# A change to a kernel

A Trainium2 kernel in Tile for eight cores. Each change is traced through the code before it is run; then its result is given, and at the end why.

## The inputs

From the reference program:

~~~python
D_MODEL = 1024
BATCH = 1
SEQ = 256
DEPTH = 2
CHUNK = 64
N_MIXERS = 2
NORM_EPS = 1e-6
ATTN_HEADS = 16
ATTN_KV_HEADS = 4
ATTN_HEAD_DIM = 64
ATTN_GROUP = ATTN_HEADS // ATTN_KV_HEADS
ATTN_WINDOW = 128
WINDOW_CHUNKS = ATTN_WINDOW // CHUNK
ROPE_THETA = 10000.0
ATTN_IN_DIM = (ATTN_HEADS + 2 * ATTN_KV_HEADS) * ATTN_HEAD_DIM
HGRN_HEADS = 8
HGRN_KEY_DIM = D_MODEL // HGRN_HEADS
HGRN_VAL_DIM = D_MODEL // HGRN_HEADS
HGRN_IN_DIM = 4 * D_MODEL
PEER_HEADS = 8
PEER_N_KEYS = 128
PEER_N_EXPERTS = PEER_N_KEYS * PEER_N_KEYS
PEER_TOPK = 16
PEER_QUERY_DIM = 256
PEER_HALF = PEER_QUERY_DIM // 2
PEER_BLOCK = 128
N_ATTN_LAYERS = (DEPTH + N_MIXERS - 1) // N_MIXERS
N_HGRN_LAYERS = DEPTH // N_MIXERS
kernel_name = "hybrid_swa_hgrn2_peer_trunk"
_drawn_inputs = setup_float32
def setup_float32(seed: int = 0) -> dict:
    key = jax.random.key(0)
    ks = jax.random.split(key, 16)
    f32 = jnp.float32
    nrm = lambda k, shape, scale: jax.random.normal(k, shape, f32) * scale
    return {
        'x': nrm(ks[0], (BATCH, SEQ, D_MODEL), 1.0),
        'mixer_norm': 1.0 + nrm(ks[1], (DEPTH, D_MODEL), 0.01),
        'attn_w_in': nrm(ks[2], (N_ATTN_LAYERS, D_MODEL, ATTN_IN_DIM), D_MODEL ** -0.5),
        'attn_sinks': nrm(ks[3], (N_ATTN_LAYERS, ATTN_HEADS), 0.5),
        'attn_w_out': nrm(ks[4], (N_ATTN_LAYERS, ATTN_HEADS * ATTN_HEAD_DIM, D_MODEL), (ATTN_HEADS * ATTN_HEAD_DIM) ** -0.5),
        'hgrn_w_in': nrm(ks[5], (N_HGRN_LAYERS, D_MODEL, HGRN_IN_DIM), D_MODEL ** -0.5),
        'hgrn_lb_raw': nrm(ks[6], (N_HGRN_LAYERS, HGRN_HEADS * HGRN_KEY_DIM), 0.5),
        'hgrn_out_norm': 1.0 + nrm(ks[7], (N_HGRN_LAYERS, HGRN_VAL_DIM), 0.01),
        'hgrn_w_out': nrm(ks[8], (N_HGRN_LAYERS, D_MODEL, D_MODEL), D_MODEL ** -0.5),
        'ffn_norm': 1.0 + nrm(ks[9], (DEPTH, D_MODEL), 0.01),
        'peer_w_q': nrm(ks[10], (DEPTH, D_MODEL, PEER_HEADS * PEER_QUERY_DIM), D_MODEL ** -0.5),
        'peer_sub_keys': nrm(ks[11], (DEPTH, PEER_HEADS, 2, PEER_N_KEYS, PEER_HALF), PEER_HALF ** -0.5),
        'peer_u': nrm(ks[12], (DEPTH, PEER_N_EXPERTS, D_MODEL), D_MODEL ** -0.5),
        'peer_v': nrm(ks[13], (DEPTH, PEER_N_EXPERTS, D_MODEL), D_MODEL ** -0.5),
        'final_norm': 1.0 + nrm(ks[14], (D_MODEL,), 0.01),
    }
def setup_float32(seed=0):
    import zlib
    import numpy as np
    out = dict(_drawn_inputs(seed))
    spreads = {}
    factors = {'mixer_norm': 6.552,
     'attn_sinks': 8.0,
     'hgrn_out_norm': 42.442,
     'ffn_norm': 25.16,
     'peer_sub_keys': 2.669,
     'peer_u': 2.932,
     'final_norm': 33.047}
    for name, (base, spread) in spreads.items():
        noise = np.random.default_rng([zlib.crc32(name.encode()), seed]).standard_normal(out[name].shape)
        drawn = base * np.exp(spread * noise) if base else spread * noise
        out[name] = __import__('jax').numpy.asarray(drawn.astype(out[name].dtype))
    for name, factor in factors.items():
        out[name] = (out[name] * factor).astype(out[name].dtype)
    return out
def setup_inputs():
    return {k: jnp.asarray(v).astype(jnp.bfloat16) for k, v in setup_float32(0).items()}
~~~

## The kernel

This version passes the check below. Parts that the changes do not touch are left out, as marked.

~~~python
import numpy as np
import ml_dtypes
from concourse import mybir
import concourse.bass as bass
BF = mybir.dt.bfloat16
F32 = mybir.dt.float32
U16 = mybir.dt.uint16
U32 = mybir.dt.uint32
AF = mybir.ActivationFunctionType
OP = mybir.AluOpType
AX = mybir.AxisListType
RG = [list(range(8))]
NEG = -1.0e30
LNEXP = "natural_log_exp_and_others"
def input_shard_spec():
    e = ("core_a", "core_b", "hbm")
    return {"peer_u": (None, e, None), "peer_v": (None, e, None)}
def _tables():
    p = np.arange(128)
    bf = ml_dtypes.bfloat16
    ident = np.eye(128)
    iota = np.broadcast_to(np.arange(128)[None, :], (128, 128))
# ... lines 23 to 41 left out
    for l in range(7):
        n = 1 << l
        same = (s >> (l + 1)) == (t >> (l + 1))
        first = ((t >> l) & 1) == 0
        mid = (t >> (l + 1) << (l + 1)) + n
        d.append(same & np.where(first, (s > t) & (s < mid), (s >= mid) & (s <= t)))
    cd = np.stack(d + [s > t, d[6], s <= t], 1).reshape(128, 10 * 128).astype(bf)
    return np.ascontiguousarray(cb), np.ascontiguousarray(cf), np.ascontiguousarray(cm), np.ascontiguousarray(cd)
def kernel(tc, ins, outs):
    nc = tc.nc
    out = outs[0]
    pid = nc.partition_id()
    V, S, G, T, Y = nc.vector, nc.scalar, nc.gpsimd, nc.tensor, nc.sync
    cbn, cfn, cmn, cdn = _tables()
# ... lines 56 to 58 left out
    cd_d = nc.inline_tensor(cdn, name="tab_span")
    def exchange(dst, src, **kw):
        with tc.collective(replica_groups=RG, shared_outs=[dst], sems=1) as cc:
            (recv,) = cc.sems
            n = cc.remote_dma_broadcast_einops(dst, src, remote_sem=recv, **kw)
            cc.wait_inc(recv, n, acquire=[dst])
    def a2a(dst, src):
        exchange(dst, src, rearrange="R p S f -> S p R f")
    def gather(dst, src):
        exchange(dst, src, repeat="R p f -> S p R f")
    from contextlib import ExitStack
    ENG = {mybir.EngineType.PE, mybir.EngineType.Activation, mybir.EngineType.DVE}
    es = ExitStack()
    pp = es.enter_context(tc.sbuf_pool(name="pp", bufs=1))
    ps = es.enter_context(tc.psum_pool(name="ps", bufs=6))
    pt = es.enter_context(tc.psum_pool(name="pt", bufs=2))
    def bank(shape, dt=F32):
        return ps.tile(shape, dt, name="bank", tag="bank")
    cb = pp.tile([128, 676], BF, name="cb")
    cf = pp.tile([128, 384], F32, name="cf")
    cm = pp.tile([128, 8, 128], U16, name="cm")
    cd = pp.tile([128, 10, 128], BF, name="cd")
    gr = pp.tile([41, 128], BF, name="gr")
    gT = pp.tile([128, 41], F32, name="gT")
    eps = pp.tile([128, 1], F32, name="eps")
    identb = cb[:, 0:128]
    iota = cb[:, 128:256]
    grid = cb[:, 256:512].rearrange("p (i k) -> p i k", i=16)
    stack = cb[:, 512:544]
    blk = cb[:, 544:548]
    onesb = cb[:, 548:676]
    identf = cf[:, 0:128]
    cosT = cf[:, 128:256].rearrange("p (j f) -> p j f", j=2)
    sinT = cf[:, 256:384].rearrange("p (j f) -> p j f", j=2)
    V.memset(eps[:], 1e-6)
    S.preload_act_table_set(LNEXP)
    wo = pp.tile([128, 8, 1024], BF, name="wo0", tag="wo")
    wh = pp.tile([128, 8, 4, 128], BF, name="wh")
    h = pp.tile([128, 8, 32], F32, name="h")
    kT = pp.tile([128, 2, 2, 128], BF, name="kT")
    iotaT = pp.tile([128, 128, 16], BF, name="iotaT")
    ap_ = ExitStack()
    at = ap_.enter_context(tc.sbuf_pool(name="at", bufs=1))
    xn_ = at.tile([128, 2, 1024], BF, name="xnat")
    w = at.tile([128, 8, 256], BF, name="w")
    sk = at.tile([128, 2], BF, name="sk")
    Y.dma_start(out=cb[:], in_=cb_d[:])
    xv = ins["x"][0].rearrange("(j p) d -> p j d", p=128)
    Y.dma_start(out=xn_[:, 0], in_=xv[:, 0])
    Y.dma_start(out=xn_[:, 1], in_=xv[:, 1])
    Y.dma_start(out=gr[0:16, :], in_=ins["mixer_norm"].rearrange("l (k p) -> (l k) p", p=128))
    Y.dma_start(out=gr[16:32, :], in_=ins["ffn_norm"].rearrange("l (k p) -> (l k) p", p=128))
    Y.dma_start(out=gr[32:40, :], in_=ins["final_norm"].rearrange("(k p) -> k p", p=128))
    Y.dma_start(out=gr[40:41, :], in_=ins["hgrn_out_norm"][:, :])
    wv_ = ins["attn_w_in"][0].rearrange("(k p) c -> p k c", p=128)
    kvh = pid // 2
    Y.dma_start(out=w[:, :, 0:128], in_=wv_[:, :, bass.ds(pid * 128, 128)])
    Y.dma_start(out=w[:, :, 128:192], in_=wv_[:, :, bass.ds(kvh * 64 + 1024, 64)])
    Y.dma_start(out=w[:, :, 192:256], in_=wv_[:, :, bass.ds(kvh * 64 + 1280, 64)])
    Y.dma_start(out=cf[:], in_=cf_d[:])
    Y.dma_start(out=sk[:], in_=ins["attn_sinks"][0:1, bass.ds(pid * 2, 2)].partition_broadcast(128))
    G.tensor_copy(iotaT[:], iota.unsqueeze(2).broadcast_to([128, 128, 16]))
    def gate(dst, ev):
        S.copy(dst, ev)
    def load_wq(l, ev=None):
        t = pp.tile([128, 8, 256], BF, name=f"wq{l}", tag="wq")
        if ev is not None:
            gate(t[0:1, 0, 0:1], ev)
        Y.dma_start(out=t[:], in_=ins["peer_w_q"][l].rearrange("(k p) c -> p k c", p=128)[:, :, bass.ds(pid * 256, 256)])
        return t
    def load_keys(l, ev=None):
        kn = pp.tile([128, 2, 128], BF, name="kn", tag="kn")
        if ev is not None:
            gate(kn[0:1, 0, 0:1], ev)
        Y.dma_start(out=kn[:], in_=ins["peer_sub_keys"][l, bass.ds(pid, 1)].rearrange("h c k d -> k (h c) d"))
        return kn
    def turn_keys(l, kn):
        b = pt.tile([128, 2, 128], BF, name="tb", tag="tb")
        for i in range(2):
            T.transpose(b[:, i], kn[:, i], identb)
        V.tensor_copy(kT[:, l], b[:])
    def load_wo(dst, w_, ev=None):
        wv = w_.rearrange("(k p) c -> p k c", p=128)
        for k in range(0, 8, 2):
            if ev is not None:
                gate(dst[0:1, k, 0:1], ev)
            Y.dma_start(out=dst[:, k : k + 2], in_=wv[:, k : k + 2])
    uTs, raws = {}, {}
    def load_u(l, cs, ev=None):
        uv = ins["peer_u"][l].rearrange("(e p) d -> p e d", p=128)
        for c in cs:
            raw = raws[l, c] = pp.tile([128, 2, 1024], BF, name="raw", tag="raw", bufs=4)
            if ev is not None:
                gate(raw[0:1, 0, 0:1], ev)
            Y.dma_start(out=raw[:], in_=uv[:, 2 * c : 2 * c + 2])
    def turn_u(l, es):
        if l not in uTs:
            uTs[l] = pp.tile([128, 16, 8, 128], BF, name=f"uT{l}", tag="uT")
        for e in es:
            b = pt.tile([128, 8, 128], BF, name="tb", tag="tb")
            for i in range(8):
                T.transpose(b[:, i], raws[l, e // 2][:, e % 2, i * 128 : (i + 1) * 128], identb)
            if e % 2 == 0:
                S.copy(uTs[l][:, e], b[:])
            else:
                V.tensor_copy(uTs[l][:, e], b[:])
    vts = {0: {}, 1: {}}
    def load_v(l, cs, ev=None):
        vv = ins["peer_v"][l].rearrange("(e p) d -> p e d", p=128)
        for c in cs:
            t = pp.tile([128, 2, 1024], BF, name=f"vt{l}{c}", tag="vt", bufs=11)
            if ev is not None:
                gate(t[0:1, 0, 0:1], ev)
            Y.dma_start(out=t[:], in_=vv[:, 2 * c : 2 * c + 2])
            vts[l][c] = t
    load_wo(wo, ins["attn_w_out"][0])
    gb = pt.tile([128, 41], BF, name="tb", tag="tb")
    T.transpose(gb[:], gr[:], identb[0:41, 0:41])
    V.tensor_copy(gT[:], gb[:])
    g_mix = [gT[:, 0:8], gT[:, 8:16]]
    g_ffn = [gT[:, 16:24], gT[:, 24:32]]
    g_fin = gT[:, 32:40]
    g_hg = gT[:, 40:41]
    xT = at.tile([128, 8, 256], BF, name="xT")
    for j in range(2):
        b = pt.tile([128, 8, 128], BF, name="tb", tag="tb")
        for k in range(8):
            T.transpose(b[:, k], xn_[:, j, k * 128 : (k + 1) * 128], identb)
        if j == 0:
            V.tensor_copy(xT[:, :, 0:128], b[:])
        else:
            S.copy(xT[:, :, 128:256], b[:])
    sq = at.tile([128, 1024], F32, name="sq")
    ssq = at.tile([128, 2], F32, name="ssq")
    rs = at.tile([128, 2], F32, name="rs")
    for j in range(2):
        S.activation(sq[:], xn_[:, j], AF.Square, accum_out=ssq[:, j : j + 1])
    S.activation(rs[:], ssq[:], AF.Ln, scale=1.0 / 1024, bias=eps[:])
    S.activation(rs[:], rs[:], AF.Exp, scale=-0.5)
    whi = at.tile([128, 8, 256], BF, name="whi")
    wlo = at.tile([128, 8, 256], BF, name="wlo")
    for k in range(8):
        V.tensor_scalar(whi[:, k], w[:, k], g_mix[0][:, k : k + 1], None, OP.mult)
    for k in range(8):
        V.scalar_tensor_tensor(wlo[:, k], w[:, k], g_mix[0][:, k : k + 1], whi[:, k], OP.mult, OP.subtract)
    xo = pp.tile([128, 8, 32], BF, name="xo")
    V.tensor_copy(xo[:], xT[:, :, bass.ds(pid * 32, 32)])
    qkv = bank([128, 2, 256])
    for j in range(2):
        for k in range(8):
            for i, ww in enumerate((whi, wlo)):
                T.matmul(qkv[:, j], xT[:, k, j * 128 : (j + 1) * 128], ww[:, k], start=(k == 0 and i == 0), stop=(k == 7 and i == 1))
    cosr = at.tile([128, 2, 64], F32, name="cosr")
    sinr = at.tile([128, 2, 64], F32, name="sinr")
    rsb = rs[:].unsqueeze(2).broadcast_to([128, 2, 64])
    V.tensor_tensor(cosr[:], cosT, rsb, OP.mult)
    V.tensor_tensor(sinr[:], sinT, rsb, OP.mult)
    qk4 = qkv[:, :, 0:192].rearrange("p j (h f) -> p j h f", h=3)
    A = at.tile([128, 2, 3, 64], F32, name="A")
    B = at.tile([128, 2, 3, 64], F32, name="B")
    C = at.tile([128, 2, 4, 64], F32, name="C")
    V.tensor_tensor(A[:], qk4, cosr[:].unsqueeze(2).broadcast_to([128, 2, 3, 64]), OP.mult)
    for o, i in ((0, 32), (32, 0)):
        V.tensor_tensor(B[:, :, :, o : o + 32], qk4[:, :, :, i : i + 32], sinr[:, :, o : o + 32].unsqueeze(2).broadcast_to([128, 2, 3, 32]), OP.mult)
    V.tensor_tensor(C[:, :, 0:3], A[:], B[:], OP.add)
    G.tensor_tensor(C[:, :, 3], A[:, :, 2], B[:, :, 2], OP.add)
    v32 = at.tile([128, 2, 64], F32, name="v32")
    V.tensor_tensor(v32[:], qkv[:, :, 192:256], rsb, OP.mult)
    vw = at.tile([128, 2, 2, 2, 64], BF, name="vw")
    G.memset(vw[64:128, :, 1, 0, :], 0.0)
    G.tensor_copy(vw[:, 0, 0], v32[:])
    G.tensor_tensor(vw[:, 1, 0], v32[:], vw[:, 0, 0], OP.subtract)
    for i in range(2):
        G.tensor_copy(vw[0:64, i, 1], vw[0:64, i, 0])
        G.tensor_copy(vw[64:128, i, 1, 1], vw[64:128, i, 0, 0])
    TQ = bank([128, 2, 256])
    for j in range(2):
        for g in range(2):
            T.transpose(TQ[:, g, j * 128 : (j + 1) * 128], C[:, j, 2 * g : 2 * g + 2, :].rearrange("p h f -> p (h f)"), identf)
    qh = at.tile([128, 2, 256], BF, name="qh")
    ql = at.tile([128, 2, 256], BF, name="ql")
    S.copy(qh[:], TQ[:])
    V.tensor_tensor(ql[:], TQ[:], qh[:], OP.subtract)
    nsk = at.tile([128, 2], F32, name="nsk")
    V.tensor_scalar(nsk[:], sk[:], -1.0, None, OP.mult)
    mx = at.tile([128, 2, 2], F32, name="mx")
    nm = at.tile([128, 2, 2], F32, name="nm")
    se = at.tile([128, 2, 2], F32, name="se")
    den = at.tile([128, 2, 2], F32, name="den")
    P = at.tile([128, 2, 2, 128], F32, name="P")
    PT = bank([128, 4, 128])
    for hh in range(2):
        r = slice(64 * hh, 64 * hh + 64)
        sc = bank([128, 2, 128])
        V.memset(sc[0:64, 0, 64:128], NEG)
        for c in range(4):
            j, par = c // 2, c % 2
            o = slice(64 * par, 64 * par + 64)
            cs = slice(c * 64, c * 64 + 64)
            if par:
                pieces = [(slice(0, 128), slice((c - 1) * 64, (c + 1) * 64))]
            else:
                pieces = [(slice(0, 64), cs)]
                if c:
                    pieces.append((slice(64, 128), slice((c - 1) * 64, c * 64)))
            for oc, kc in pieces:
                for i, (a, b) in enumerate(((qh, qh), (qh, ql), (ql, qh))):
                    T.matmul(sc[o, j, oc], a[r, 0, cs], b[r, 1, kc], start=(i == 0), stop=(i == 2))
        V.tensor_reduce(mx[:, hh], sc[:], AX.X, OP.max)
        V.tensor_scalar(nm[:, hh], mx[:, hh], -0.125, nsk[:, hh : hh + 1], OP.mult, OP.min)
        V.tensor_scalar(se[:, hh], nm[:, hh], nsk[:, hh : hh + 1], None, OP.subtract)
        for j in range(2):
            S.activation(P[:, hh, j], sc[:, j], AF.Exp, scale=0.125, bias=nm[:, hh, j : j + 1], accum_out=den[:, hh, j : j + 1])
    S.activation(se[:], se[:], AF.Exp)
    V.tensor_tensor(den[:], den[:], se[:], OP.add)
    V.reciprocal(den[:], den[:])
    for hh in range(2):
        for j in range(2):
            V.tensor_scalar(P[:, hh, j], P[:, hh, j], den[:, hh, j : j + 1], None, OP.mult)
            T.transpose(PT[:, hh * 2 + j], P[:, hh, j], identf)
    ph = at.tile([128, 4, 128], BF, name="ph")
    pl = at.tile([128, 4, 128], BF, name="pl")
    S.copy(ph[:], PT[:])
    V.tensor_tensor(pl[:], PT[:], ph[:], OP.subtract)
    oT = bank([128, 256])
    for hh in range(2):
        for c in range(4):
            j, par = c // 2, c % 2
            vv = vw[:, :, 1 - par, j]
            src = slice(64 * par, 64 * par + 64)
            for i, (a, b) in enumerate(((0, ph), (0, pl), (1, ph))):
                T.matmul(oT[64 * hh : 64 * hh + 64, c * 64 : c * 64 + 64], vv[:, a], b[:, hh * 2 + j, src], start=(i == 0), stop=(i == 2))
    osb = at.tile([128, 8, 32], F32, name="osb")
    V.tensor_copy(osb[:], oT[:].rearrange("p (s t) -> p s t", s=8))
    orc = pp.tile([128, 8, 32], F32, name="orc")
    a2a(orc[:], osb[:])
    ap_.close()
    turn_keys(0, load_keys(0))
    wq0 = load_wq(0)
    for c in range(8):
        load_u(0, [c])
        turn_u(0, [2 * c, 2 * c + 1])
    load_v(0, range(0, 3), orc[0:1, 0, 0:1])
    def proj_out(rc, hi_lo):
        n = 2 if hi_lo else 1
        if hi_lo:
            oh = pp.tile([128, 8, 2, 32], BF, name="oh")
            S.copy(oh[:, :, 0], rc)
            V.tensor_tensor(oh[:, :, 1], rc, oh[:, :, 0], OP.subtract)
            r = lambda k: oh[:, k].rearrange("p a t -> p (a t)")
        else:
            r = lambda k: rc[:, k]
        po = bank([128, 8, n * 32])
        for d in range(8):
            for k in range(8):
                T.matmul(po[:, d], wo_cur[0][:, k, d * 128 : (d + 1) * 128], r(k), start=(k == 0), stop=(k == 7))
        return po
    wo_cur = [wo]
    po = proj_out(orc[:], True)
    V.tensor_tensor(h[:], xo[:], po[:, :, 0:32], OP.add)
    V.tensor_tensor(h[:], h[:], po[:, :, 32:64], OP.add)
    def norm(pool, gain):
        hs = pool.tile([128, 8, 32], BF, name="hs")
        hg = pool.tile([128, 8, 32], F32, name="hg")
        rb = pool.tile([128, 32], F32, name="rb")
        S.preload_act_table_set(LNEXP)
        S.activation(hs[:], h[:], AF.Square)
        V.tensor_tensor(hg[:], h[:], gain.unsqueeze(2).broadcast_to([128, 8, 32]), OP.mult)
        ss = bank([128, 32])
        for k in range(8):
            T.matmul(ss[:], onesb, hs[:, k], start=(k == 0), stop=(k == 7))
        S.activation(rb[:], ss[:], AF.Ln, scale=1.0 / 1024, bias=eps[:])
        S.activation(rb[:], rb[:], AF.Exp, scale=-0.5)
        xf = pool.tile([128, 8, 32], F32, name="xf")
        V.tensor_tensor(xf[:], hg[:], rb[:].unsqueeze(1).broadcast_to([128, 8, 32]), OP.mult)
        return xf
    def peer(l, wqt, hook, pre=lambda: None):
        with tc.manual_schedule(engines=ENG):
            peer_body(l, wqt, hook, pre)
    def peer_body(l, wqt, hook, pre=lambda: None):
        vt = vts[l]
        with tc.sbuf_pool(name=f"pe{l}", bufs=1, reuse_waits="tile") as pe:
            am = pe.tile([128, 2, 3, 128], BF, name="am")
            V.memset(am[:], 0.0)
            xf = norm(pe, g_ffn[l])
            xb = pe.tile([128, 8, 32], BF, name="xb")
            S.copy(xb[:], xf[:])
            xa = pe.tile([128, 8, 256], BF, name="xa")
            parts = [xa]
            if l == 0:
                xlo = pe.tile([128, 8, 32], BF, name="xlo")
                V.tensor_tensor(xlo[:], xf[:], xb[:], OP.subtract)
                xl = pe.tile([128, 8, 256], BF, name="xl")
                parts.append(xl)
                with tc.collective(replica_groups=RG, shared_outs=[xa[:], xl[:]], sems=2) as cc:
                    ns = []
                    for sem, dst, src in zip(cc.sems, (xa, xl), (xb, xlo)):
                        ns.append(cc.remote_dma_broadcast_einops(dst[:], src[:].rearrange("p k t -> p (k t)"), remote_sem=sem, repeat="R p f -> S p R f"))
                    for sem, dst, n in zip(cc.sems, (xa, xl), ns):
                        cc.wait_inc(sem, n, acquire=[dst[:]])
            else:
                gather(xa[:], xb[:].rearrange("p k t -> p (k t)"))
            pre()
            uT = uTs[l]
            hook("gather", parts[-1][0:1, 0, 0:1])
            xr = xa[:].rearrange("p r (k t) -> p r k t", k=8)
            q1 = pe.tile([128, 2, 2, 8, 16], BF, name="q1")
            q2 = pe.tile([128, 2, 2, 8, 16], BF, name="q2")
# ... lines 367 to 380 left out
            act = pe.tile([128, 8, 16, 32], BF, name="act")
            def scores(hf):
                sp = bank([128, 2, 128])
                qq = (q1, q2) if l == 0 else (q1,)
                for c in range(2):
                    for i, q in enumerate(qq):
                        T.matmul(sp[:, c], q[:, c, hf].rearrange("p r t -> p (r t)"), kT[:, l, c], start=(i == 0), stop=(i == len(qq) - 1))
                ss_[hf] = pe.tile([128, 2, 128], F32, name="s", bufs=2)
                S.copy(ss_[hf][:], sp[:])
            def run(ops):
                for f in ops:
                    f()
            def weave(a, b):
                r = []
                for i in range(max(len(a), len(b))):
                    r += a[i : i + 1] + b[i : i + 1]
                return r
            def top1(hf):
                s = ss_[hf]
                v = sv[hf] = pe.tile([128, 2, 16], F32, name="sv", bufs=2)
                ix = si[hf] = pe.tile([128, 2, 16], U16, name="si", bufs=2)
                tmp = pe.tile([128, 2, 128], F32, name="tmp", bufs=2)
# ... lines 403 to 410 left out
            def top2(hf):
                v = sv[hf]
                t = lambda shape, dt, name, bufs=2: pe.tile(shape, dt, name=name, bufs=bufs)
# ... lines 414 to 420 left out
                L = t([128, 3, 16], F32, "L")
# ... lines 422 to 450 left out
            def send_lists(hf):
                lp = bank([128, 3, 128])
                for q in range(3):
                    T.matmul(lp[:, q], am[:, hf, q], identb, start=True, stop=True)
                lsb = pe.tile([128, 8, 3, 16], BF, name="lsb", bufs=2)
                S.copy(lsb[:].rearrange("p r q t -> p q r t"), lp[:].rearrange("p q (r t) -> p q r t", r=8))
                lrs[hf] = pe.tile([128, 8, 48], BF, name="lr", bufs=2)
                a2a(lrs[hf][:], lsb[:].rearrange("p r q t -> p r (q t)"))
            def onehots(hf):
# ... lines 460 to 463 left out
                ls = pe.tile([128, 3, 16], BF, name="ls", bufs=2)
                V.tensor_copy(ls[:].rearrange("p q t -> p (q t)"), lq[:])
                bc_ = lambda q: ls[:, q].unsqueeze(1).broadcast_to([128, 128, 16])
                bt = pe.tile([128, 128, 16], BF, name="bt")
                a_ = pe.tile([128, 128, 16], BF, name="a_")
# ... lines 469 to 472 left out
            def gates(hf, bt, a_):
                g = pe.tile([128, 8, 16, 16], BF, name="g")
# ... lines 475 to 484 left out
                gd = pe.tile([128, 8, 16, 16], BF, name="gd", bufs=2)
                a2a(gd[:].rearrange("p r i t -> p r (i t)"), g[:].rearrange("p s i t -> p s (i t)"))
                return gd
            def acts(*units):
                for u in units:
                    e = 2 * u
                    b = bank([128, 2, 256])
                    for i in range(2):
                        for k in range(8):
                            T.matmul(b[:, i], uT[:, e + i, k], xr[:, :, k], start=(k == 0), stop=(k == 7))
                    S.activation(act[:, :, e : e + 2].rearrange("p r e t -> p e r t"), b[:].rearrange("p e (r t) -> p e r t", r=8), AF.Gelu)
            def gated(hf, gd):
                H = pe.tile([128, 8, 16, 16], BF, name="H", bufs=2)
                V.tensor_tensor(H[:].rearrange("p r i t -> p (r i) t"), gd[:].rearrange("p r i t -> p (r i) t"), act[:, :, :, hf * 16 : hf * 16 + 16].rearrange("p r i t -> p (r i) t"), OP.mult)
                pv = pe.tile([128, 8, 8, 16], BF, name="pv")
                return H, pv
            def down(dh, H, pv):
                b = bank([128, 4, 128])
                for d in range(4):
                    col = (dh * 4 + d) * 128
                    for e in range(16):
                        T.matmul(b[:, d], vt[e // 2][:, e % 2, col : col + 128], H[:, :, e, :], start=(e == 0), stop=(e == 15))
                ov = pv[:, :, dh * 4 : dh * 4 + 4].rearrange("p s d t -> p d s t")
                iv = b[:].rearrange("p d (s t) -> p d s t", s=8)
                if dh == 0:
                    V.tensor_copy(ov, iv)
                else:
                    S.copy(ov, iv)
            def send_out(pv):
                rv = pe.tile([128, 8, 128], BF, name="rv", bufs=2)
                a2a(rv[:], pv[:].rearrange("p s d t -> p s (d t)"))
                return rv
            def add_out(hf, rv):
                sm = bank([128, 8, 16])
                for r in range(8):
                    T.matmul(sm[:], identb, rv[:, r], start=(r == 0), stop=(r == 7))
                hv = h[:, :, hf * 16 : hf * 16 + 16]
                V.tensor_tensor(hv, hv, sm[:], OP.add)
            scores(0)
            scores(1)
# ... lines 525 to 553 left out
            add_out(1, send_out(pv1))
    whv = ins["hgrn_w_in"][0].rearrange("(k p) (q c) -> p k q c", p=128, q=4)
    nxt = {}
    def load_wh(qs, ev):
        for q in qs:
            gate(wh[0:1, 0, q, 0:1], ev)
            Y.dma_start(out=wh[:, :, q], in_=whv[:, :, q, bass.ds(pid * 128, 128)])
    def hook0(name, ev):
        if name == "gather":
            load_v(0, range(3, 8), ev)
        elif name == "lists0":
            load_wh((1, 0), ev)
        elif name == "lists1":
            load_wh((3, 2), ev)
            gate(cm[0:1, 0, 0:1], ev)
            Y.dma_start(out=cm[:], in_=cm_d[:].rearrange("p (l t) -> p l t", l=8))
            gate(cd[0:1, 0, 0:1], ev)
            Y.dma_start(out=cd[:], in_=cd_d[:].rearrange("p (l t) -> p l t", l=10))
        elif name == "g0":
            nxt["wo"] = pp.tile([128, 8, 1024], BF, name="wo1", tag="wo")
            load_wo(nxt["wo"], ins["hgrn_w_out"][0], ev)
        elif name == "g1":
            load_v(1, range(0, 3), ev)
            load_u(1, range(0, 4), ev)
            nxt["kn"] = load_keys(1, ev)
            nxt["wq"] = load_wq(1, ev)
    peer(0, wq0, hook0)
    wo1 = nxt["wo"]
    wq1 = nxt["wq"]
    ms = ExitStack()
    ms.enter_context(tc.manual_schedule(engines=ENG))
    orc2 = pp.tile([128, 8, 32], BF, name="orc2")
    with tc.sbuf_pool(name="hg", bufs=1, reuse_waits="tile") as hp:
        xf = norm(hp, g_mix[1])
        xb = hp.tile([128, 8, 32], BF, name="xb")
        V.tensor_copy(xb[:], xf[:])
        xa = hp.tile([128, 8, 256], BF, name="xa")
        gather(xa[:], xb[:].rearrange("p k t -> p (k t)"))
        Sm = hp.tile([128, 2, 128], BF, name="Sm")
        V.memset(Sm[:], 0.0)
        turn_keys(1, nxt["kn"])
        turn_u(1, range(0, 4))
        xr = xa[:].rearrange("p r (k t) -> p r k t", k=8)
        pf, pq, pi, pg = [bank([128, 256]) for _ in range(4)]
        for dst, q in ((pf, 1), (pq, 0), (pi, 2), (pg, 3)):
            for k in range(8):
                T.matmul(dst[:], wh[:, k, q], xr[:, :, k], start=(k == 0), stop=(k == 7))
        ev = xa[0:1, 0, 0:1]
        load_u(1, range(4, 6), ev)
        load_v(1, range(3, 8), ev)
        f32t = lambda name: hp.tile([128, 256], F32, name=name)
        bft = lambda name: hp.tile([128, 256], BF, name=name)
        def absv(dst, src):
            S.activation(dst[:], src[:], AF.Abs)
        def softplus(dst, src):
            S.activation(dst[:], src[:], AF.Exp, scale=-1.0)
            S.activation(dst[:], dst[:], AF.Ln, bias=1.0)
        def logsig(dst, x, sp_):
            V.scalar_tensor_tensor(dst[:], x[:], 0.0, sp_[:], OP.min, OP.subtract)
        af, lf = f32t("af"), f32t("lf")
        absv(af, pf)
        softplus(af, af)
        logsig(lf, pf, af)
        lh = hp.tile([128, 2, 256], BF, name="lh")
        V.tensor_copy(lh[:, 0], lf[:])
        V.tensor_tensor(lh[:, 1], lf[:], lh[:, 0], OP.subtract)
        lt = pt.tile([128, 2, 2, 128], BF, name="tb", tag="tb")
        for i in range(2):
            for j in range(2):
                T.transpose(lt[:, i, j], lh[:, i, j * 128 : (j + 1) * 128], identb)
        lT = hp.tile([128, 2, 2, 128], BF, name="lT")
        V.tensor_copy(lT[:], lt[:])
# ... lines 626 to 636 left out
        E = hp.tile([128, 8, 256], BF, name="E")
        zq = hp.tile([128, 8, 256], BF, name="zq")
        zk = hp.tile([128, 8, 256], BF, name="zk")
        S7 = hp.tile([128, 128], BF, name="S7")
        def span(a):
            b = bank([128, 2, 2, 128])
            for j in range(2):
                m = cd[:, 8:10] if a == 3 and j == 1 else cd[:, 2 * a : 2 * a + 2]
                for i in range(2):
                    T.matmul(b[:, :, j], lT[:, i, j], m, start=(i == 0), stop=(i == 1))
            S.activation(E[:, 2 * a : 2 * a + 2].rearrange("p l t -> p (l t)"), b[:].rearrange("p l j t -> p (l j t)"), AF.Exp)
        def scaled(a):
            for z, w_ in ((zk, kb), (zq, qb)):
                V.tensor_tensor(z[:, 2 * a : 2 * a + 2], E[:, 2 * a : 2 * a + 2], w_[:].unsqueeze(1).broadcast_to([128, 2, 256]), OP.mult)
        def pairs(a):
            b = bank([128, 2, 2, 128])
            for i in range(2):
                l = 2 * a + i
                lhs = zk[:, l] if l < 7 else kb[:]
                rhs = zq[:, l] if l < 7 else qb[:]
                for j in range(2):
                    js = slice(j * 128, (j + 1) * 128)
                    T.matmul(b[:, i, j], lhs[:, js], rhs[:, js], start=True, stop=True)
            return b
        def take(a, b):
            for i in range(2):
                V.copy_predicated(Sm[:], cm[:, 2 * a + i].unsqueeze(1).broadcast_to([128, 2, 128]), b[:, i])
# ... lines 664 to 668 left out
        b3 = pairs(3)
        b7 = bank([128, 128])
        T.matmul(b7[:], zk[:, 7, 0:128], zq[:, 7, 128:256], start=True, stop=True)
        scaled(2)
        take(3, b3)
        span(0)
        b2 = pairs(2)
        S.copy(S7[:], b7[:])
        vp = pt.tile([128, 2, 128], BF, name="tb", tag="tb")
        for j in range(2):
            T.transpose(vp[:, j], vT[:, j * 128 : (j + 1) * 128], identb)
        scaled(1)
        take(2, b2)
        b1 = pairs(1)
        vb = hp.tile([128, 2, 128], BF, name="vb")
        S.copy(vb[:], vp[:])
        ag, lg = f32t("ag"), f32t("lg")
        absv(ag, pg)
# ... lines 687 to 690 left out
        logsig(lg, pg, ag)
        S.activation(lg[:], lg[:], AF.Exp)
        take(0, b0)
        o = bank([128, 256])
        T.matmul(o[:, 128:256], vb[:, 0], S7[:], start=True, stop=False)
        T.matmul(o[:, 128:256], vb[:, 1], Sm[:, 1], start=False, stop=True)
        T.matmul(o[:, 0:128], vb[:, 0], Sm[:, 0], start=True, stop=True)
        os_ = bft("os_")
        S.activation(os_[:], o[:], AF.Square)
        sgg = f32t("sgg")
        V.scalar_tensor_tensor(sgg[:], pg[:], g_hg, lg[:], OP.mult, OP.mult)
        og = f32t("og")
        V.tensor_tensor(og[:], o[:], sgg[:], OP.mult)
        ss = bank([128, 256])
        T.matmul(ss[:], onesb, os_[:], start=True, stop=True)
        rb = f32t("rb2")
        S.activation(rb[:], ss[:], AF.Ln, scale=1.0 / 128, bias=eps[:])
        S.activation(rb[:], rb[:], AF.Exp, scale=-0.5)
        ob = hp.tile([128, 8, 32], BF, name="ob")
        V.tensor_tensor(ob[:].rearrange("p s t -> p (s t)"), og[:], rb[:], OP.mult)
        a2a(orc2[:], ob[:])
        turn_u(1, range(4, 8))
        load_u(1, range(6, 8))
    wo_cur[0] = wo1
    po = proj_out(orc2[:], False)
    V.tensor_tensor(h[:], h[:], po[:], OP.add)
    ms.close()
    peer(1, wq1, lambda name, ev: None, pre=lambda: turn_u(1, range(8, 16)))
    with tc.sbuf_pool(name="fin", bufs=1, reuse_waits="tile") as fp:
        xf = norm(fp, g_fin)
        yb = fp.tile([128, 8, 32], BF, name="yb")
        V.tensor_copy(yb[:], xf[:])
        yt = pt.tile([32, 8, 128], BF, name="tb", tag="tb")
        for k in range(8):
            T.transpose(yt[:, k], yb[:, k], identb)
        ys = fp.tile([32, 1024], BF, name="ys")
        V.tensor_copy(ys[:], yt[:].rearrange("p k d -> p (k d)"))
        ya = fp.tile([32, 8, 1024], BF, name="ya")
        gather(ya[:], ys[:])
        Y.dma_start(out=out[0].rearrange("(r t) d -> t r d", r=8), in_=ya[:])
    es.close()
~~~

## The check

Each version is built for the chip and then run in the instruction-level simulator with its race detector on. The run must end, and the outputs must be finite and agree with the reference within bounds. A version can fail by a data race, a semaphore race, a deadlock, NaN or inf, wrong values, a read of memory that it has not written, or a refusal by the build. The simulator fills memory that was never written with NaN and refuses most reads of bytes that still belong to an earlier tile. Tile gives a tile its slot at its first write; tiles of one tag take their slots in the order in which the code first writes them, while other ready work may be reordered; a deadlock over slots is found when the kernel is built. The race detector takes semaphore waits and drains, with what follows from them, as order. Queue order serves between TensorE's matmuls and transposes, except in the row-tile case below; on another engine it does not order a compute instruction's write after an earlier compute instruction's read, whatever the distance. It also counts as data races, when nothing orders them, two engines on one PSUM bank and 32-partition quadrant, reads included; two matmuls from different row tiles of one tiling mode into one bank and quadrant; and two Pool instructions in which different Q7 cores both read or both write the same 16 partitions, the cores being counted from each operand's start partition. A wait on an engine's compute instruction covers its earlier compute instructions. Most reads of SBUF or PSUM bytes last written under another tensor's name are refused, padding included.

## Change 1, to the kernel above

~~~diff
--- before.py
+++ after.py
@@ -90,8 +90,11 @@
     identf = cf[:, 0:128]
     cosT = cf[:, 128:256].rearrange("p (j f) -> p j f", j=2)
     sinT = cf[:, 256:384].rearrange("p (j f) -> p j f", j=2)
+    ms0 = ExitStack()
+    ms0.enter_context(tc.manual_schedule(engines=ENG))
+    zz = pp.tile([128, 512], BF, name="zz")
+    V.memset(zz[:], 0.0)
     V.memset(eps[:], 1e-6)
-    S.preload_act_table_set(LNEXP)
     wo = pp.tile([128, 8, 1024], BF, name="wo0", tag="wo")
     wh = pp.tile([128, 8, 4, 128], BF, name="wh")
     h = pp.tile([128, 8, 32], F32, name="h")
@@ -102,19 +105,21 @@
     xn_ = at.tile([128, 2, 1024], BF, name="xnat")
     w = at.tile([128, 8, 256], BF, name="w")
     sk = at.tile([128, 2], BF, name="sk")
+    xv = ins["x"][0].rearrange("(j p) d -> p j d", p=128)
+    S.dma_start(out=xn_[:, 0], in_=xv[:, 0])
+    S.dma_start(out=xn_[:, 1], in_=xv[:, 1])
+    S.preload_act_table_set(LNEXP)
     Y.dma_start(out=cb[:], in_=cb_d[:])
-    xv = ins["x"][0].rearrange("(j p) d -> p j d", p=128)
-    Y.dma_start(out=xn_[:, 0], in_=xv[:, 0])
-    Y.dma_start(out=xn_[:, 1], in_=xv[:, 1])
     Y.dma_start(out=gr[0:16, :], in_=ins["mixer_norm"].rearrange("l (k p) -> (l k) p", p=128))
     Y.dma_start(out=gr[16:32, :], in_=ins["ffn_norm"].rearrange("l (k p) -> (l k) p", p=128))
     Y.dma_start(out=gr[32:40, :], in_=ins["final_norm"].rearrange("(k p) -> k p", p=128))
     Y.dma_start(out=gr[40:41, :], in_=ins["hgrn_out_norm"][:, :])
     wv_ = ins["attn_w_in"][0].rearrange("(k p) c -> p k c", p=128)
     kvh = pid // 2
-    Y.dma_start(out=w[:, :, 0:128], in_=wv_[:, :, bass.ds(pid * 128, 128)])
-    Y.dma_start(out=w[:, :, 128:192], in_=wv_[:, :, bass.ds(kvh * 64 + 1024, 64)])
-    Y.dma_start(out=w[:, :, 192:256], in_=wv_[:, :, bass.ds(kvh * 64 + 1280, 64)])
+    for k in (slice(0, 4), slice(4, 8)):
+        Y.dma_start(out=w[:, k, 0:128], in_=wv_[:, k, bass.ds(pid * 128, 128)])
+        Y.dma_start(out=w[:, k, 128:192], in_=wv_[:, k, bass.ds(kvh * 64 + 1024, 64)])
+        Y.dma_start(out=w[:, k, 192:256], in_=wv_[:, k, bass.ds(kvh * 64 + 1280, 64)])
     Y.dma_start(out=cf[:], in_=cf_d[:])
     Y.dma_start(out=sk[:], in_=ins["attn_sinks"][0:1, bass.ds(pid * 2, 2)].partition_broadcast(128))
     G.tensor_copy(iotaT[:], iota.unsqueeze(2).broadcast_to([128, 128, 16]))
@@ -151,14 +156,14 @@
             if ev is not None:
                 gate(raw[0:1, 0, 0:1], ev)
             Y.dma_start(out=raw[:], in_=uv[:, 2 * c : 2 * c + 2])
-    def turn_u(l, es):
+    def turn_u(l, es, eng=None):
         if l not in uTs:
             uTs[l] = pp.tile([128, 16, 8, 128], BF, name=f"uT{l}", tag="uT")
         for e in es:
             b = pt.tile([128, 8, 128], BF, name="tb", tag="tb")
             for i in range(8):
                 T.transpose(b[:, i], raws[l, e // 2][:, e % 2, i * 128 : (i + 1) * 128], identb)
-            if e % 2 == 0:
+            if (eng or ("S", "V")[e % 2]) == "S":
                 S.copy(uTs[l][:, e], b[:])
             else:
                 V.tensor_copy(uTs[l][:, e], b[:])
@@ -171,7 +176,16 @@
                 gate(t[0:1, 0, 0:1], ev)
             Y.dma_start(out=t[:], in_=vv[:, 2 * c : 2 * c + 2])
             vts[l][c] = t
+    load_u(0, range(2))
+    kn0 = load_keys(0)
+    wq0 = load_wq(0)
+    load_u(0, range(2, 4))
     load_wo(wo, ins["attn_w_out"][0])
+    warm = bank([128, 512])
+    def spin(n):
+        for _ in range(n):
+            T.matmul(warm[:], zz[:, 0:128], zz[:], start=True, stop=True)
+    spin(6)
     gb = pt.tile([128, 41], BF, name="tb", tag="tb")
     T.transpose(gb[:], gr[:], identb[0:41, 0:41])
     V.tensor_copy(gT[:], gb[:])
@@ -179,144 +193,136 @@
     g_ffn = [gT[:, 16:24], gT[:, 24:32]]
     g_fin = gT[:, 32:40]
     g_hg = gT[:, 40:41]
-    xT = at.tile([128, 8, 256], BF, name="xT")
-    for j in range(2):
-        b = pt.tile([128, 8, 128], BF, name="tb", tag="tb")
-        for k in range(8):
-            T.transpose(b[:, k], xn_[:, j, k * 128 : (k + 1) * 128], identb)
-        if j == 0:
-            V.tensor_copy(xT[:, :, 0:128], b[:])
-        else:
-            S.copy(xT[:, :, 128:256], b[:])
     sq = at.tile([128, 1024], F32, name="sq")
     ssq = at.tile([128, 2], F32, name="ssq")
     rs = at.tile([128, 2], F32, name="rs")
     for j in range(2):
         S.activation(sq[:], xn_[:, j], AF.Square, accum_out=ssq[:, j : j + 1])
+    xh = at.tile([128, 8, 256], BF, name="xh")
+    xl0 = at.tile([128, 8, 256], BF, name="xl0")
+    xo = pp.tile([128, 8, 32], BF, name="xo")
+    for a in range(2):
+        b = pt.tile([128, 4, 256], BF, name="tb", tag="tb")
+        for k in range(4):
+            for j in range(2):
+                T.transpose(b[:, k, j * 128 : (j + 1) * 128], xn_[:, j, (4 * a + k) * 128 : (4 * a + k + 1) * 128], identb)
+        for k in range(4):
+            K = 4 * a + k
+            S.activation(xh[:, K], b[:, k], AF.Copy, scale=g_mix[0][:, K : K + 1])
+            V.scalar_tensor_tensor(xl0[:, K], b[:, k], g_mix[0][:, K : K + 1], xh[:, K], OP.mult, OP.subtract)
+        V.tensor_copy(xo[:, 4 * a : 4 * a + 4], b[:, :, bass.ds(pid * 32, 32)])
     S.activation(rs[:], ssq[:], AF.Ln, scale=1.0 / 1024, bias=eps[:])
     S.activation(rs[:], rs[:], AF.Exp, scale=-0.5)
-    whi = at.tile([128, 8, 256], BF, name="whi")
-    wlo = at.tile([128, 8, 256], BF, name="wlo")
-    for k in range(8):
-        V.tensor_scalar(whi[:, k], w[:, k], g_mix[0][:, k : k + 1], None, OP.mult)
-    for k in range(8):
-        V.scalar_tensor_tensor(wlo[:, k], w[:, k], g_mix[0][:, k : k + 1], whi[:, k], OP.mult, OP.subtract)
-    xo = pp.tile([128, 8, 32], BF, name="xo")
-    V.tensor_copy(xo[:], xT[:, :, bass.ds(pid * 32, 32)])
-    qkv = bank([128, 2, 256])
-    for j in range(2):
-        for k in range(8):
-            for i, ww in enumerate((whi, wlo)):
-                T.matmul(qkv[:, j], xT[:, k, j * 128 : (j + 1) * 128], ww[:, k], start=(k == 0 and i == 0), stop=(k == 7 and i == 1))
+    spin(6)
+    qkv = [bank([128, 256]) for _ in range(2)]
+    for i, xx in enumerate((xh, xl0)):
+        for j in range(2):
+            for k in range(8):
+                T.matmul(qkv[j][:], xx[:, k, j * 128 : (j + 1) * 128], w[:, k], start=(k == 0 and i == 0), stop=(k == 7 and i == 1))
     cosr = at.tile([128, 2, 64], F32, name="cosr")
     sinr = at.tile([128, 2, 64], F32, name="sinr")
-    rsb = rs[:].unsqueeze(2).broadcast_to([128, 2, 64])
-    V.tensor_tensor(cosr[:], cosT, rsb, OP.mult)
-    V.tensor_tensor(sinr[:], sinT, rsb, OP.mult)
-    qk4 = qkv[:, :, 0:192].rearrange("p j (h f) -> p j h f", h=3)
+    nsk = at.tile([128, 2], F32, name="nsk")
+    for j in range(2):
+        V.tensor_scalar(cosr[:, j], cosT[:, j], rs[:, j : j + 1], None, OP.mult)
+        V.tensor_scalar(sinr[:, j], sinT[:, j], rs[:, j : j + 1], None, OP.mult)
+    V.tensor_scalar(nsk[:], sk[:], -1.0, None, OP.mult)
     A = at.tile([128, 2, 3, 64], F32, name="A")
     B = at.tile([128, 2, 3, 64], F32, name="B")
     C = at.tile([128, 2, 4, 64], F32, name="C")
-    V.tensor_tensor(A[:], qk4, cosr[:].unsqueeze(2).broadcast_to([128, 2, 3, 64]), OP.mult)
-    for o, i in ((0, 32), (32, 0)):
-        V.tensor_tensor(B[:, :, :, o : o + 32], qk4[:, :, :, i : i + 32], sinr[:, :, o : o + 32].unsqueeze(2).broadcast_to([128, 2, 3, 32]), OP.mult)
-    V.tensor_tensor(C[:, :, 0:3], A[:], B[:], OP.add)
-    G.tensor_tensor(C[:, :, 3], A[:, :, 2], B[:, :, 2], OP.add)
-    v32 = at.tile([128, 2, 64], F32, name="v32")
-    V.tensor_tensor(v32[:], qkv[:, :, 192:256], rsb, OP.mult)
     vw = at.tile([128, 2, 2, 2, 64], BF, name="vw")
     G.memset(vw[64:128, :, 1, 0, :], 0.0)
-    G.tensor_copy(vw[:, 0, 0], v32[:])
-    G.tensor_tensor(vw[:, 1, 0], v32[:], vw[:, 0, 0], OP.subtract)
+    TQ = [bank([128, 2, 128]) for _ in range(2)]
+    qh = at.tile([128, 2, 256], BF, name="qh")
+    ql = at.tile([128, 2, 256], BF, name="ql")
+    for j in range(2):
+        qk3 = qkv[j][:, 0:192].rearrange("p (h f) -> p h f", h=3)
+        V.tensor_tensor(A[:, j], qk3, cosr[:, j].unsqueeze(1).broadcast_to([128, 3, 64]), OP.mult)
+        for o, i in ((0, 32), (32, 0)):
+            V.tensor_tensor(B[:, j, :, o : o + 32], qk3[:, :, i : i + 32], sinr[:, j, o : o + 32].unsqueeze(1).broadcast_to([128, 3, 32]), OP.mult)
+        S.activation(vw[:, 0, 0, j], qkv[j][:, 192:256], AF.Copy, scale=rs[:, j : j + 1])
+        V.tensor_tensor(C[:, j, 0:3], A[:, j], B[:, j], OP.add)
+        V.tensor_tensor(C[:, j, 3], A[:, j, 2], B[:, j, 2], OP.add)
+        V.scalar_tensor_tensor(vw[:, 1, 0, j], qkv[j][:, 192:256], rs[:, j : j + 1], vw[:, 0, 0, j], OP.mult, OP.subtract)
     for i in range(2):
         G.tensor_copy(vw[0:64, i, 1], vw[0:64, i, 0])
         G.tensor_copy(vw[64:128, i, 1, 1], vw[64:128, i, 0, 0])
-    TQ = bank([128, 2, 256])
+    sc = [bank([128, 2, 128]) for _ in range(2)]
+    V.memset(sc[0][0:64, :, 64:128], NEG)
     for j in range(2):
         for g in range(2):
-            T.transpose(TQ[:, g, j * 128 : (j + 1) * 128], C[:, j, 2 * g : 2 * g + 2, :].rearrange("p h f -> p (h f)"), identf)
-    qh = at.tile([128, 2, 256], BF, name="qh")
-    ql = at.tile([128, 2, 256], BF, name="ql")
-    S.copy(qh[:], TQ[:])
-    V.tensor_tensor(ql[:], TQ[:], qh[:], OP.subtract)
-    nsk = at.tile([128, 2], F32, name="nsk")
-    V.tensor_scalar(nsk[:], sk[:], -1.0, None, OP.mult)
+            T.transpose(TQ[j][:, g], C[:, j, 2 * g : 2 * g + 2, :].rearrange("p h f -> p (h f)"), identf)
+        jc = slice(j * 128, (j + 1) * 128)
+        S.copy(qh[:, :, jc], TQ[j][:])
+        V.tensor_tensor(ql[:, :, jc], TQ[j][:], qh[:, :, jc], OP.subtract)
+        if j == 0:
+            turn_u(0, [0], "S")
     mx = at.tile([128, 2, 2], F32, name="mx")
     nm = at.tile([128, 2, 2], F32, name="nm")
     se = at.tile([128, 2, 2], F32, name="se")
     den = at.tile([128, 2, 2], F32, name="den")
     P = at.tile([128, 2, 2, 128], F32, name="P")
-    PT = bank([128, 4, 128])
-    for hh in range(2):
-        r = slice(64 * hh, 64 * hh + 64)
-        sc = bank([128, 2, 128])
-        V.memset(sc[0:64, 0, 64:128], NEG)
-        for c in range(4):
-            j, par = c // 2, c % 2
-            o = slice(64 * par, 64 * par + 64)
-            cs = slice(c * 64, c * 64 + 64)
-            if par:
-                pieces = [(slice(0, 128), slice((c - 1) * 64, (c + 1) * 64))]
-            else:
-                pieces = [(slice(0, 64), cs)]
-                if c:
-                    pieces.append((slice(64, 128), slice((c - 1) * 64, c * 64)))
-            for oc, kc in pieces:
-                for i, (a, b) in enumerate(((qh, qh), (qh, ql), (ql, qh))):
-                    T.matmul(sc[o, j, oc], a[r, 0, cs], b[r, 1, kc], start=(i == 0), stop=(i == 2))
-        V.tensor_reduce(mx[:, hh], sc[:], AX.X, OP.max)
-        V.tensor_scalar(nm[:, hh], mx[:, hh], -0.125, nsk[:, hh : hh + 1], OP.mult, OP.min)
-        V.tensor_scalar(se[:, hh], nm[:, hh], nsk[:, hh : hh + 1], None, OP.subtract)
-        for j in range(2):
-            S.activation(P[:, hh, j], sc[:, j], AF.Exp, scale=0.125, bias=nm[:, hh, j : j + 1], accum_out=den[:, hh, j : j + 1])
-    S.activation(se[:], se[:], AF.Exp)
-    V.tensor_tensor(den[:], den[:], se[:], OP.add)
-    V.reciprocal(den[:], den[:])
-    for hh in range(2):
-        for j in range(2):
-            V.tensor_scalar(P[:, hh, j], P[:, hh, j], den[:, hh, j : j + 1], None, OP.mult)
-            T.transpose(PT[:, hh * 2 + j], P[:, hh, j], identf)
-    ph = at.tile([128, 4, 128], BF, name="ph")
-    pl = at.tile([128, 4, 128], BF, name="pl")
-    S.copy(ph[:], PT[:])
-    V.tensor_tensor(pl[:], PT[:], ph[:], OP.subtract)
+    Pn = at.tile([128, 2, 2, 128], BF, name="Pn")
+    ph = at.tile([128, 2, 2, 128], BF, name="ph")
+    for j in range(2):
+        for hh in range(2):
+            r = slice(64 * hh, 64 * hh + 64)
+            for c in (2 * j, 2 * j + 1):
+                par = c % 2
+                o = slice(64 * par, 64 * par + 64)
+                cs = slice(c * 64, c * 64 + 64)
+                if par:
+                    pieces = [(slice(0, 128), slice((c - 1) * 64, (c + 1) * 64))]
+                else:
+                    pieces = [(slice(0, 64), cs)]
+                    if c:
+                        pieces.append((slice(64, 128), slice((c - 1) * 64, c * 64)))
+                for oc, kc in pieces:
+                    for i, (a, b) in enumerate(((qh, qh), (qh, ql), (ql, qh))):
+                        T.matmul(sc[j][o, hh, oc], a[r, 0, cs], b[r, 1, kc], start=(i == 0), stop=(i == 2))
+        V.tensor_reduce(mx[:, j], sc[j][:], AX.X, OP.max)
+        V.scalar_tensor_tensor(nm[:, j], mx[:, j], -0.125, nsk[:], OP.mult, OP.min)
+        V.tensor_tensor(se[:, j], nm[:, j], nsk[:], OP.subtract)
+        for hh in range(2):
+            S.activation(P[:, j, hh], sc[j][:, hh], AF.Exp, scale=0.125, bias=nm[:, j, hh : hh + 1], accum_out=den[:, j, hh : hh + 1])
+        S.activation(se[:, j], se[:, j], AF.Exp)
+    turn_u(0, [1], "V")
+    turn_keys(0, kn0)
+    for j in range(2):
+        V.tensor_tensor(den[:, j], den[:, j], se[:, j], OP.add)
+        V.reciprocal(den[:, j], den[:, j])
+        PT = pt.tile([128, 2, 128], BF, name="tb", tag="tb")
+        for hh in range(2):
+            V.tensor_scalar(Pn[:, j, hh], P[:, j, hh], den[:, j, hh : hh + 1], None, OP.mult)
+            T.transpose(PT[:, hh], Pn[:, j, hh], identb)
+        S.copy(ph[:, j], PT[:])
     oT = bank([128, 256])
-    for hh in range(2):
-        for c in range(4):
+    for c in range(4):
+        for hh in range(2):
             j, par = c // 2, c % 2
             vv = vw[:, :, 1 - par, j]
             src = slice(64 * par, 64 * par + 64)
-            for i, (a, b) in enumerate(((0, ph), (0, pl), (1, ph))):
-                T.matmul(oT[64 * hh : 64 * hh + 64, c * 64 : c * 64 + 64], vv[:, a], b[:, hh * 2 + j, src], start=(i == 0), stop=(i == 2))
-    osb = at.tile([128, 8, 32], F32, name="osb")
-    V.tensor_copy(osb[:], oT[:].rearrange("p (s t) -> p s t", s=8))
-    orc = pp.tile([128, 8, 32], F32, name="orc")
-    a2a(orc[:], osb[:])
+            for i in range(2):
+                T.matmul(oT[64 * hh : 64 * hh + 64, c * 64 : c * 64 + 64], vv[:, i], ph[:, j, hh, src], start=(i == 0), stop=(i == 1))
+    osb = at.tile([128, 8, 2, 32], BF, name="osb")
+    oT8 = oT[:].rearrange("p (s t) -> p s t", s=8)
+    S.copy(osb[:, :, 0], oT8)
+    V.tensor_tensor(osb[:, :, 1], oT8, osb[:, :, 0], OP.subtract)
+    orc = pp.tile([128, 8, 2, 32], BF, name="orc")
+    a2a(orc[:].rearrange("p r a t -> p r (a t)"), osb[:].rearrange("p s a t -> p s (a t)"))
+    turn_u(0, range(2, 8))
     ap_.close()
-    turn_keys(0, load_keys(0))
-    wq0 = load_wq(0)
-    for c in range(8):
-        load_u(0, [c])
-        turn_u(0, [2 * c, 2 * c + 1])
-    load_v(0, range(0, 3), orc[0:1, 0, 0:1])
-    def proj_out(rc, hi_lo):
-        n = 2 if hi_lo else 1
-        if hi_lo:
-            oh = pp.tile([128, 8, 2, 32], BF, name="oh")
-            S.copy(oh[:, :, 0], rc)
-            V.tensor_tensor(oh[:, :, 1], rc, oh[:, :, 0], OP.subtract)
-            r = lambda k: oh[:, k].rearrange("p a t -> p (a t)")
-        else:
-            r = lambda k: rc[:, k]
+    def proj_out(rc, n):
         po = bank([128, 8, n * 32])
         for d in range(8):
             for k in range(8):
-                T.matmul(po[:, d], wo_cur[0][:, k, d * 128 : (d + 1) * 128], r(k), start=(k == 0), stop=(k == 7))
+                T.matmul(po[:, d], wo_cur[0][:, k, d * 128 : (d + 1) * 128], rc[:, k], start=(k == 0), stop=(k == 7))
         return po
     wo_cur = [wo]
-    po = proj_out(orc[:], True)
+    po = proj_out(orc[:].rearrange("p r a t -> p r (a t)"), 2)
+    load_u(0, range(4, 8), orc[0:1, 0, 0, 0:1])
     V.tensor_tensor(h[:], xo[:], po[:, :, 0:32], OP.add)
     V.tensor_tensor(h[:], h[:], po[:, :, 32:64], OP.add)
+    ms0.close()
     def norm(pool, gain):
         hs = pool.tile([128, 8, 32], BF, name="hs")
         hg = pool.tile([128, 8, 32], F32, name="hg")
@@ -560,7 +566,7 @@
             Y.dma_start(out=wh[:, :, q], in_=whv[:, :, q, bass.ds(pid * 128, 128)])
     def hook0(name, ev):
         if name == "gather":
-            load_v(0, range(3, 8), ev)
+            load_v(0, range(0, 8), ev)
         elif name == "lists0":
             load_wh((1, 0), ev)
         elif name == "lists1":
@@ -577,7 +583,7 @@
             load_u(1, range(0, 4), ev)
             nxt["kn"] = load_keys(1, ev)
             nxt["wq"] = load_wq(1, ev)
-    peer(0, wq0, hook0)
+    peer(0, wq0, hook0, pre=lambda: turn_u(0, range(8, 16)))
     wo1 = nxt["wo"]
     wq1 = nxt["wq"]
     ms = ExitStack()
@@ -712,7 +718,7 @@
         turn_u(1, range(4, 8))
         load_u(1, range(6, 8))
     wo_cur[0] = wo1
-    po = proj_out(orc2[:], False)
+    po = proj_out(orc2[:], 1)
     V.tensor_tensor(h[:], h[:], po[:], OP.add)
     ms.close()
     peer(1, wq1, lambda name, ev: None, pre=lambda: turn_u(1, range(8, 16)))
~~~

### Trace

1. The hunks, in order.
 a. `ms0` puts PE, ACT and DVE under `manual_schedule` from the start; new `zz` [128,512] BF in `pp`.
 b. The `x` loads move to the ACT queue; `w` is loaded in six DMAs instead of three.
 c. `turn_u` gains `eng`.
 d. `load_u(0, 0..3)`, keys and `wq` are issued early (tags `raw`, `kn`, `wq`); new `warm` bank and `spin`.
 e. The gain moves from `w` to `x`: `xh`, `xl0`; `xo` is read from PSUM tile `b`; `qkv` becomes two banks.
 f. Rope is done per j; `TQ` becomes two banks; `vw` is filled by ACT and DVE.
 g. `sc` becomes one bank per j instead of one per hh; softmax is per j; `PT` becomes BF on tag `tb`.
 h. The `oT` loop is reordered with two terms; `osb` and `orc` become BF high/low pairs; `proj_out` takes n.
 i. `load_u(0, 4..7)` is gated on `orc`; `load_v(0, 0..7)` moves to the "gather" hook; `turn_u(0, 8..15)` runs in `pre`.

2. Start and warm-up. `V.memset(zz[:], 0.0)` writes all of `zz` before `T.matmul(warm[:], zz[:, 0:128], zz[:], ...)`. The output is 512 fp32, or 2048 bytes, exactly one bank. `warm` is never read, and its last writer is the second `spin(6)`, so its slot comes free after that.

3. `w` split: `slice(0, 4)` and `slice(4, 8)` with columns 0:128, 128:192 and 192:256 cover [8,256] entirely. The qkv matmul reads `w[:, k]`, all written.

4. Slots of `raw` (bufs=4). Chunks c=0..3 are written ungated. Their readers: `turn_u(0,[0],"S")` and `turn_u(0,[1],"V")` finish chunk 0, and `turn_u(0, range(2, 8))` finishes chunks 1 to 3. Chunks 4..7 come after those in program order, each with `gate(raw[0:1,0,0:1], ev)` on ACT. By then all four slots have had their last reader. `pre` then turns e=8..15, chunks 4..7, before `load_u(1, ...)` in hook "g1". No cycle.

5. Slots of `vt` (bufs=11): 8 for layer 0 at "gather", 3 for layer 1 at "g1", making 11; layer 1's other five come after layer 0's `down`. `kn` and `wq` each have one slot, reused at "g1" as `kn` was already last read by `turn_keys(0, kn0)`. Nothing blocks here.

6. Gained x. `b` is [128,4,256] BF = 2048 bytes, one bank. For a=0, eight transposes fill k 0..3 and both j; for a=1 the same with xn columns 512..1023. Then `S.activation(xh[:, K], b[:, k], AF.Copy, scale=g_mix...)` and `V.scalar_tensor_tensor(xl0[:, K], b[:, k], ..., xh[:, K], ...)`: DVE has one PSUM input and SBUF others, which is legal. Does ACT reading k+1 collide with DVE reading k in one bank? Tile serializes a same-bank pair of two different engines within one tensor, so that closes.

7. Rope and values. `cosT[:, j]` [128,64] times `rs[:, j:j+1]`; A, B and C are filled for j=0 and 1, with h 0..3 of C covered by `C[:, j, 0:3]` and `C[:, j, 3]`. `vw[:, 0, 0, j]` by ACT and `vw[:, 1, 0, j]` by DVE fill variant 0; the Pool copies fill variant 1 for partitions 0:64 both j, for 64:128 j=1, and the memset fills 64:128 j=0. All of `vw` is written.

8. Banks of tag `bank` (6). First writes in order: `warm`, `qkv[0]`, `qkv[1]`, `sc[0]` (the memset), `TQ[0]`, `TQ[1]`, then `sc[1]` as the seventh, taking `warm`'s freed slot; `oT` and `po` then take slots whose readers are done. No slot deadlock shows.

9. Score banks: which entries are written? For j=0, c=0 writes `sc[0][0:64, hh, 0:64]`, c=1 writes `sc[0][64:128, hh, 0:128]`; the memset writes `sc[0][0:64, :, 64:128]`. For j=1, c=2 writes 0:64 in two pieces and c=3 writes the upper half. Every entry is written before `V.tensor_reduce(mx[:, j], sc[j][:], ...)`, and each three-term group closes before the next opens, so first_mm flags do not destroy sums in program order.

10. Score banks: which PE tiles write them? `r = slice(64 * hh, 64 * hh + 64)` and `T.matmul(sc[j][o, hh, oc], a[r, 0, cs], b[r, 1, kc], ...)`. The contraction runs over partitions 0:64 for hh=0 and 64:128 for hh=1; the stationary operand has 64 columns. So these are 64x64 tiles at rows 0 and 64. Trips for j=0:
 hh=0, c=0: tile (0,0), output partitions 0:64, columns 0:64 of `sc[0]`, three matmuls.
 hh=0, c=1: tile (0,64), partitions 64:128, three matmuls.
 hh=1, c=0: tile (64,0), partitions 0:64, columns 128:192 of the same `sc[0]`.
 hh=1, c=1: tile (64,64), partitions 64:128.
 `sc[0]` is 256 fp32 = 1 KiB per partition, inside one bank. So row tiles 0 and 64 both write bank `sc[0]`, quadrants 0 and 1 (and then 2 and 3).
 Before the change, `sc = bank([128, 2, 128])` stood inside the hh loop, so each row tile had its own bank.

11. Does anything order the two row tiles? The operands `qh` and `ql` were complete before hh=0, and no ACT or DVE instruction stands between the hh=0 and hh=1 matmuls: the first reader is `V.tensor_reduce`, after both. So PE takes no wait that follows from the completion of hh=0's matmuls. Both are TensorE writes, and for such a pair only queue order applies. The Trainium skill, on the PSUM page, says different row tiles cannot access one bank at the same time and that software must synchronize them; it measured PSUM_COLLISION or silently wrong sums. The check counts exactly this as a data race. The same holds for j=1 in `sc[1]`: c=2 and c=3 with hh=0 then hh=1.

12. `oT`: is it the same hazard? `T.matmul(oT[64*hh...], vv[:, i], ph[:, j, hh, src], ...)`: `src` slices the free dimension, and the contraction covers all 128 partitions. There is one row tile; hh selects column tiles on disjoint partitions. No hazard there. The transposes for `TQ`, `PT` and `b` also contract over 128 partitions.

13. Remaining places. `PT` [128,2,128] BF and `Pn` BF match for the transpose through `identb`. `osb` [128,8,2,32] flattens to 64 per shard, matching `orc` and `proj_out(..., 2)`; `po` [128,8,64] fp32 is 2 KiB. `orc[0:1, 0, 0, 0:1]` indexes the four-dimensional tile properly. `oh` is gone and has no reader left. The space change is small: `whi`, `wlo`, `xT`, `pl` go while `xh`, `xl0`, `zz` come.

14. Weighing. Slots, shapes and written bytes close, and no build refusal follows from the printed lines. The certain fault is step 10: two row tiles write one bank and quadrants with no wait between, on every schedule, since PE's order is fixed. It is met in the first score block, before any value could be compared. The forecast is a data race in `sc[0]`.

Verdict before the run: it fails with a data race (chance of passing: 4 in 100).

### Result

The version failed with a data race.

~~~text
concourse.bass_interp.WorkerRaceCondition: Worker process crashed during simulation: 1 (exit code 1), 2 (exit code 1), 3 (exit code 1), 4 (exit code 1), 5 (exit code 1), 6 (exit code 1), 7 (exit code 1), 8 (exit code 1)
Worker 1 raised bass_rust.PsumBankConflict: PSUM bank conflict (core 0): PE WRITE(bank_297) and the earlier PE WRITE(bank_297) both use PSUM bank 1, partitions 0-31, and nothing orders them: the earlier instruction is PE instruction #148 and engine PE is only synchronized with PE instructions through #124. PSUM collision: two Tensor Engine matmuls from different row tiles (stationary operands at SBUF partitions 0 and 64, tiling mode 64x64) write the same PSUM bank quadrant (partitions 0-63 and 0-63) without ordering. The PE array runs different row tiles of one tiling mode concurrently; on trn [cut]
Prior Instruction I-328 :  PE Matmult out=[dt.float32@bank_297_set:[[256, 64], [1, 64]]] in=[dt.bfloat16@qh_277_set+256:[[512, 64], [1, 64]], dt.bfloat16@ql_278_set:[[512, 64], [1, 64]]] start_tensor_calc=False stop_tensor_calc=True tile_size=(64, 64) tile_position=(0, 0) ldweights=False  layer=timed_kernel
Current Instruction I-332 :  PE Matmult out=[dt.float32@bank_297_set+128:[[256, 64], [1, 64]]] in=[dt.bfloat16@qh_277_set+33024:[[512, 64], [1, 64]], dt.bfloat16@qh_277_set+32768:[[512, 64], [1, 64]]] start_tensor_calc=True stop_tensor_calc=False tile_size=(64, 64) tile_position=(64, 0) ldweights=False  layer=timed_kernel
Prior Instruction Traceback:
File "kernel.py", line 281, in kernel
T.matmul(sc[j][o, hh, oc], a[r, 0, cs], b[r, 1, kc], start=(i == 0), stop=(i == 2))
Current Instruction Traceback:
File "kernel.py", line 281,
~~~

## Trying a fix

Step 10 found this fault. The message's bank_297 is `sc[0]`: I-328, tile_position (0, 0), closes an hh=0 group, and I-332, at (64, 0), opens hh=1 at offset 128. A repair needs one bank per row tile in both j halves.

~~~diff
--- before.py
+++ after.py
@@ -247,6 +247,7 @@
         G.tensor_copy(vw[0:64, i, 1], vw[0:64, i, 0])
         G.tensor_copy(vw[64:128, i, 1, 1], vw[64:128, i, 0, 0])
-    sc = [bank([128, 2, 128]) for _ in range(2)]
-    V.memset(sc[0][0:64, :, 64:128], NEG)
+    sc = [[bank([128, 128]) for _ in range(2)] for _ in range(2)]
+    for hh in range(2):
+        V.memset(sc[0][hh][0:64, 64:128], NEG)
     for j in range(2):
         for g in range(2):
@@ -279,10 +280,11 @@
                 for oc, kc in pieces:
                     for i, (a, b) in enumerate(((qh, qh), (qh, ql), (ql, qh))):
-                        T.matmul(sc[j][o, hh, oc], a[r, 0, cs], b[r, 1, kc], start=(i == 0), stop=(i == 2))
-        V.tensor_reduce(mx[:, j], sc[j][:], AX.X, OP.max)
+                        T.matmul(sc[j][hh][o, oc], a[r, 0, cs], b[r, 1, kc], start=(i == 0), stop=(i == 2))
+        for hh in range(2):
+            V.tensor_reduce(mx[:, j, hh : hh + 1], sc[j][hh][:], AX.X, OP.max)
         V.scalar_tensor_tensor(nm[:, j], mx[:, j], -0.125, nsk[:], OP.mult, OP.min)
         V.tensor_tensor(se[:, j], nm[:, j], nsk[:], OP.subtract)
         for hh in range(2):
-            S.activation(P[:, j, hh], sc[j][:, hh], AF.Exp, scale=0.125, bias=nm[:, j, hh : hh + 1], accum_out=den[:, j, hh : hh + 1])
+            S.activation(P[:, j, hh], sc[j][hh][:], AF.Exp, scale=0.125, bias=nm[:, j, hh : hh + 1], accum_out=den[:, j, hh : hh + 1])
         S.activation(se[:, j], se[:, j], AF.Exp)
     turn_u(0, [1], "V")
~~~

Each score bank now receives matmuls from one row tile only, for j=0 and j=1. The cost is four score banks instead of two. With `TQ[0]` and `TQ[1]` they fill the six slots of `ps`; `warm` and both `qkv` banks have had their last use before `sc[1]` is first written, so no slot cycle follows. A fault hidden behind the first stop remains possible: the half-range Pool copies of `vw`, or the dropped low part of `P` in the values. Chance of passing: 74 in 100.

The patched version passed the check.

The pass confirms that one bank per (j, hh) removes the race in both j halves, and that six slots suffice, with no second fault that the check finds; the patched version was not run on a chip. It cures the fault without a wait and keeps the softmax per j. Separate banks were not the only repair: a wait for the completion of the hh=0 matmuls before the hh=1 matmuls would also order the two row tiles. It gives up two more banks and the single reduction over both heads. Two tiles indexed by hh, with j inside, would have needed only two banks, but would tie the j=1 matmuls to the j=0 reads.

## Why change 1 failed

The deciding rule, in the message and on the Trainium skill's PSUM page, is that different row tiles must not write one bank and quadrant concurrently. In the passing kernel `sc = bank([128, 2, 128])` inside the hh loop protected these lines. A chip would be harmed: the skill reports error 1004 at four or more fp32 columns per matmul; these have at least 64.

The trace in hindsight. Steps 10 and 11 decided it, and the runs bear them out.

Step 8's order of first writes holds for the failing version: the memset of `sc[0]` is fourth and `TQ[0]` is fifth. In the patched version the two memsets are fourth and fifth, the `TQ` banks sixth and seventh, and the `sc[1]` banks eighth and ninth; it too was built without a slot deadlock.

The failing version reached simulation, which settles the doubts over slot deadlock and build refusal. The pass of the patched version settles the rest within the check: the same-bank reads of step 6, the slots of steps 4 and 5, the single row tile of step 12, the later shapes of step 13, and the values with `P` rounded to BF.

To carry over. When score tiles of several heads are merged into one PSUM tile, check the stationary operand's start partition of each matmul: heads at partitions 0 and 64 are different row tiles, and where matmuls of one tiling mode write outputs that share a 32-partition quadrant they need separate banks, or a wait or an explicit drain between them.
